# A change to a kernel

A Trainium2 kernel in Tile. Each change is traced through the code before it is run; then its result is given, and at the end why.

## The inputs

From the reference program:

~~~python
D_MODEL = 1024
BATCH = 1
SEQ = 2048
DEPTH = 1
HEAD_DIM = 64
N_ATTN_HEADS = 12
ATTN_WIDTH = N_ATTN_HEADS * HEAD_DIM
N_FOURIER_GROUPS = 4
FOURIER_GROUP_DIM = 64
FOURIER_WIDTH = N_FOURIER_GROUPS * FOURIER_GROUP_DIM
MIX_WIDTH = ATTN_WIDTH + FOURIER_WIDTH
IN_PROJ_WIDTH = 3 * ATTN_WIDTH + FOURIER_WIDTH
DILATED_PATTERNS = ((128, 1), (512, 4), (2048, 16))
N_REL_BUCKETS = 32
REL_MAX_DISTANCE = 1024
D_FF = 2816
CONV_WIDTH = 3
EPS = 1e-6
NEG_INF = -1e30
kernel_name = "hymba_dilated_fnet_convglu_block"
_first_inputs = setup_inputs
_narrow_inputs = setup_inputs
~~~

The reference program's inputs, by name, type and shape:

~~~text
x: float32 [1, 2048, 1024]
norm_mix_gain: float32 [1, 1024]
w_in: float32 [1, 1024, 2560]
attn_out_gain: float32 [1, 768]
rel_bias_table: float32 [32, 12]
fourier_w: float32 [1, 4, 64, 64]
fourier_b: float32 [1, 4, 64]
fourier_out_gain: float32 [1, 256]
w_out: float32 [1, 1024, 1024]
norm_ffn_gain: float32 [1, 1024]
w_gate: float32 [1, 1024, 2816]
w_val: float32 [1, 1024, 2816]
conv_w: float32 [1, 3, 2816]
conv_b: float32 [1, 2816]
w_down: float32 [1, 2816, 1024]
final_norm_gain: float32 [1024]
~~~

## The kernel

This version passes the check below. Parts that the changes do not touch are left out, as marked.

~~~python
import math
from contextlib import ExitStack
import numpy as np
import concourse.bass as bass
import concourse.tile as tile
import concourse.bass_isa as bass_isa
from concourse import mybir
F32 = mybir.dt.float32
F16 = mybir.dt.float16
BF16 = mybir.dt.bfloat16
I32 = mybir.dt.int32
AF = mybir.ActivationFunctionType
OP = mybir.AluOpType
AX = mybir.AxisListType.X
PSUM = bass.MemoryType.PSUM
DRAM = bass.MemoryType.DRAM
S = 2048
D = 1024
# ... lines 19 to 21 left out
KT = D // 128
# ... lines 23 to 31 left out
RW = HD + 2
# ... lines 33 to 78 left out
class Staged:
    def __init__(self, block, key, col, tag, queue):
        self.b, self.tag = block, tag
        self.st = block.wst.tile([128, KT, 256], F32, name="wst_v")
        n = IN_W if key == "w_in" else D
# ... lines 84 to 116 left out
class Block:
# ... lines 118 to 197 left out
    def run(self):
        tc, nc, io = self.tc, self.nc, self.io
        with ExitStack() as ctx:
# ... lines 201 to 204 left out
            self.x2_d = self.dram.tile([S, D], F32, name="x2_d")
            self.wst = ec(self.pool("wst", 2))
            with ExitStack() as mid:
# ... lines 208 to 214 left out
                self.gc = ctx.enter_context(self.pool("ga", 1))
# ... lines 216 to 225 left out
    def pool(self, name, bufs, space=None, **kw):
# ... lines 227 to 229 left out
    def gains(self, first):
# ... lines 231 to 243 left out
        yield
# ... lines 245 to 254 left out
        yield
# ... lines 256 to 266 left out
        yield
# ... lines 268 to 278 left out
    def mixer(self):
# ... lines 280 to 283 left out
        with ExitStack() as ctx:
# ... lines 285 to 289 left out
            pv = tc.alloc_tile_pool(name="pv", bufs=1, side="right", reuse_waits="tile")
# ... lines 291 to 311 left out
    def bias_load(self, xr):
        self.hot, tab = [], xr.tile([32, NH], F32, name="tab")
        self.dma(tab, self.io["rel_bias_table"])
        for j in range(3):
            t = xr.tile([128, D], F32, name="x", bufs=4)
# ... lines 317 to 330 left out
    def project(self, pv):
        nc, io, sm = self.nc, self.io, self.small
        xr = self.tc.alloc_tile_pool(name="xr", bufs=1, side="right", reuse_waits="tile")
        uT = self.uT = [self.fu.tile([128, 2, S], F16, name=f"uT{j}") for j in range(2)]
        rows, stat, W = {}, {}, {}
        def load(c, js=range(4), queue=nc.sync):
            for j in js:
                rows.setdefault(c, []).append(xr.tile([128, D], F32, name="x", bufs=4))
                queue.dma_start(rows[c][j], sub(io["x"], (4 * c + j) * 128 * D, [[D, 128], [1, D]]))
        def squares(c, js):
            if js[0] == 0:
                stat[c] = sm.tile([128, 4], F32, name="xss")
            for j in js:
                sq = xr.tile([128, D], BF16, name="sq")
                nc.scalar.activation(sq, rows[c][j], AF.Square, accum_out=stat[c][:, j:j + 1])
        def norm(c, js):
            r = self.rstd(stat[c][:, js[0]:js[-1] + 1], D, "xr", width=4)
# ... lines 348 to 354 left out
        def fourier_in(c, j):
            o, sl, js = self.mmtile(), slice(c * 512, (c + 1) * 512), slice(j * 128, (j + 1) * 128)
            w = W["f"]
# ... lines 358 to 366 left out
        next(gains)
# ... lines 368 to 372 left out
        next(gains)
# ... lines 374 to 376 left out
        next(gains)
# ... lines 378 to 397 left out
        def first_f():
            self.finv = self.const.tile([128, 1], F32, name="finv")
            nc.vector.tensor_copy(self.finv, wf.inv)
            wf.split(halves(W["f"]))
        def bound_f():
            W["f"] = xr.tile([128, 2, KT, 256], F16, name="wf")
            wf.bound(W["f"][:, 0]).root()
        def next_load():
            W["1"] = self.staged("w_in", 2 * AW + 256, "w1")
        def next_split():
            W["1"] = W["1"].split(halves(pv.tile([128, 2, KT, 256], F16, name="w_v")))
        gains = self.gains(False)
        at(0, "V", 0, bound_f, *(lambda k=k: half_turn(k, 1) for k in range(KT)))
        at(0, "V", 1, lambda: next(gains), lambda: self.qk_load(0), lambda: load(1), wf.scale, first_f)
        at(0, "V", 2, self.qk_bound)
        at(0, "V", 3, lambda: self.qk_scale(0), lambda: self.qk_split(0, False), lambda: self.qk_split(1), lambda: next(gains))
# ... lines 414 to 420 left out
        at(0, "U", 1, lambda: next(gains), lambda: self.channel_load(xr))
        at(1, "V", 1, lambda: self.channel_map(xr))
        at(2, "V", 1, lambda: self.fourier_tables(range(2)))
        for n, steps in ((0, ((1, "V", 0), (1, "V", 2), (1, "V", 3), (1, "Q", 2), (1, "Q", 8), (2, "V", 0), (2, "V", 2),
# ... lines 425 to 427 left out
            for a in steps:
                at(*a, lambda out=out: next(out))
        self.wo_steps = out
        at(2, "V", 3, next_load)
        at(2, "Q", 4, lambda: W["1"].top().unit())
        at(2, "Q", 8, lambda: W["1"].scale())
# ... lines 434 to 439 left out
        for c in range(4):
# ... lines 441 to 455 left out
            for q in range(16):
                next(qk)()
# ... lines 458 to 463 left out
        return W["1"]
# ... lines 465 to 534 left out
    def qk_units(self, p):
# ... lines 536 to 561 left out
        for c in range(S // 512):
            for i in range(2):
                for k in range(KT):
                    yield lambda c=c, i=i, k=k: part(c, i, k)
# ... lines 566 to 592 left out
        at = lambda n, fn: self.timers.setdefault(40 * p + n, []).append(fn)
# ... lines 594 to 631 left out
    def attention(self, hT):
# ... lines 633 to 635 left out
        for p in range(self.pairs):
# ... lines 637 to 639 left out
            for b in self.order(p):
                for R, groups, fin in self.batches(p, b):
                    for tiles, h, t0, done in groups:
                        for fn in self.timers.pop(self.G, []):
                            fn()
                        us = [u for u in (next(fill, None) for _ in range(self.share(p, count))) if u]
# ... lines 646 to 648 left out
                        if p + 2 == self.pairs and count == 40:
                            assert next(fill, None) is None
# ... lines 651 to 656 left out
                            next(self.fourier)
# ... lines 658 to 670 left out
    def batches(self, p, b):
        at = self.at
        if b == 0:
            for q4 in range(4):
                R = at.tile([128, 4, 2, RW], F32, name="R0", bufs=7)
# ... lines 676 to 681 left out
                yield R, groups, None
        elif b == 1:
            for rho in range(4):
                R = at.tile([128, 4, 2, RW], F32, name="R", bufs=4)
# ... lines 686 to 689 left out
                yield R, groups, lambda R=R, rho=rho: self.rows_dma(R, self.acc_d[1], p * S * 2 * RW, 2 * RW, 4, rho,
                                                                    0, slice(0, 3), 3, out=True)
        else:
            for g in range(4):
                R = at.tile([128, 4, 2, RW], F32, name="R", bufs=4)
                tiles = [(16, 4 * g + j, None) for j in range(4)]
                yield R, [(tiles, h, 0, h == 1) for h in range(2)], lambda R=R, g=g: self.dma(
# ... lines 697 to 759 left out
    def group(self, p, h, b, tiles, R, t0):
        nc, at, ps = self.nc, self.at, self.ps
# ... lines 762 to 813 left out
        def sums():
# ... lines 815 to 836 left out
        return scores, expo, turn, rest, sums, rows
# ... lines 838 to 849 left out
        nc, at, sm = self.nc, self.at, self.small
# ... lines 851 to 876 left out
    def channel_map(self, xr):
        nc, io, sm = self.nc, self.io, self.small
        ch, wb = self.ch, self.wb
        cwf = xr.tile([128, D], BF16, name="sq").bitcast(F32).rearrange("p (a b n) -> p a b n", a=2, b=2)
# ... lines 881 to 899 left out
    def fourier(self, uT, pv, w1):
# ... lines 901 to 911 left out
        G = fp.tile([128, 16, 256], F32, name="G")
        X = [G[:, r] for r in range(9)]
        Y = [None] + [G[:, 8 + r] for r in range(1, 8)]
        A, B, M = OP.add, OP.subtract, OP.mult
# ... lines 916 to 935 left out
        def gather(i):
            g, r = gs.pop(i), R[i]
            if i == 0:
                stt(X[0], fb, self.kap[:, 1:2], g[:, :256], op0=M, op1=A)
            elif i == 1:
                nc.scalar.activation(X[8], g[:, :256], AF.Copy)
                tt(X[0], X[0], X[8], op=A)
                stt(X[8], X[8], -2.0, X[0], op0=M, op1=A)
# ... lines 944 to 946 left out
            else:
                m = gs.pop("m")
                tt(X[r], g[:, :256], m[:, :256], op=A)
                tt(Y[r], g[:, 256:], m[:, 256:], op=B)
                r = 8 - r
                if r in (1, 2, 3):
                    tt(X[r], X[r], X[8 - r], op=A)
                    stt(X[8 - r], X[8 - r], -2.0, X[r], op0=M, op1=A)
                    tt(Y[r], Y[r], Y[8 - r], op=B)
                    stt(Y[8 - r], Y[8 - r], 2.0, Y[r], op0=M, op1=A)
# ... lines 957 to 967 left out
        for i in range(-1, 16):
# ... lines 969 to 984 left out
            for n, fn in ((1, lambda: next(wo)), (3, w2_load), (5, lambda: next(wo)), (7, lambda: w2[0].top().unit()),
                          (9, lambda: next(wo)), (11, lambda: w2[0].scale()), (13, w2_split)):
                if i == n:
                    fn()
        dft = self.dft16(fp, X, Y)
        norm = {}
        def more():
            if next(dft, None):
# ... lines 993 to 1003 left out
        for n in range(len(vs)):
# ... lines 1005 to 1012 left out
            if n == 14:
# ... lines 1014 to 1017 left out
                yield "rows"
            if n == 18:
                yield "loaded"
        for fn in todo:
            fn()
    def dft16(self, fp, X, Y):
# ... lines 1024 to 1027 left out
        A, B, M = OP.add, OP.subtract, OP.mult
# ... lines 1029 to 1044 left out
        E, M1, M2, M3 = X[:5], Y[1], Y[2], Y[3]
# ... lines 1046 to 1050 left out
        yield
# ... lines 1052 to 1060 left out
        yield
        ends(2, C2, S2)
        ends(6, b, M2)
        O0, O1, O2, O3 = X[8], X[7], X[6], X[5]
        P1, P2, P3, Y4 = Y[7], Y[6], Y[5], Y[4]
# ... lines 1066 to 1073 left out
        yield
# ... lines 1075 to 1085 left out
        yield
# ... lines 1087 to 1119 left out
    def out_weights(self, pool, n):
        nc, sm = self.nc, self.small
        if n == 0:
            self.p_d = self.dram.tile([S, D], F32, name="p_d")
            self.wo_d = self.dram.tile([128, 2, KT, D], F16, name="wo_d")
# ... lines 1125 to 1127 left out
        yield
        for i in range(2):
            st[i].top(am[:, i:i + 1])
            if i == 0:
                yield
        nc.vector.tensor_tensor(am[:, 0:1], am[:, 0:1], am[:, 1:2], op=OP.max)
        m = self.all_max(am[:, 0:1], "wo")
        yield
# ... lines 1136 to 1140 left out
        yield
        for i in range(4):
# ... lines 1143 to 1146 left out
            yield
    def fourier_out(self):
# ... lines 1149 to 1155 left out
        def load(t):
            out[t] = self.wst.tile([128, KT, 256], F32, name="wst_v").rearrange("p (j k) n -> p j (k n)", j=2)
            self.dma(out[t], sub(io["x"], t * 128 * D, [[D, 128], [128 * D, 2], [1, D]]))
        def part(t, n):
# ... lines 1160 to 1168 left out
            if n == 1 and t % 2 == 1:
                src = out.pop(t0)
                self.after(1, lambda: self.dma(sub(self.p_d, t0 * 128 * D, [[D, 128], [128 * D, 2], [1, D]]), src))
        load(0)
        yield
        for t in range(16):
            for n in range(2):
                yield lambda t=t, n=n: part(t, n)
            if t == 3:
                self.wo = self.wp.tile([128, 2, 6, D], F16, name="wo")
# ... lines 1179 to 1216 left out
    def out_proj(self):
# ... lines 1218 to 1220 left out
        with ExitStack() as ctx:
# ... lines 1222 to 1225 left out
            gain = op.tile([128, D], F32, name="gain")
            self.dma(gain, sub(io["norm_ffn_gain"], 0, [[0, 128], [1, D]]))
            def load(n):
                x = op.tile([128, D], F32, name="x2", bufs=3)
                self.tok_dma(x, n, self.p_d, D, queue=nc.scalar)
# ... lines 1231 to 1239 left out
            def h_square(n, ss):
                self.tok_dma(xs[n], n, self.x2_d, D, out=True, queue=nc.scalar)
                st[n] = op.tile([128, 2, D], F16, name="hst", bufs=2)
                nc.scalar.activation(st[n][:, 0].bitcast(BF16), xs[n], AF.Square, scale=D ** -0.5, accum_out=ss)
            def h_norm(n, r):
                hs[n] = h = op.tile([128, D], F32, name="h2", bufs=2)
# ... lines 1246 to 1255 left out
            load(0)
            load(1)
            for n in range(N + 1):
                if n + 3 < N:
                    self.m_load(n + 3)
                if n < N:
                    products(n, 0)
                    products(n, 1)
                if n in (4, 7, 9, 10, 11, 12):
                    self.W0 = next(w0)
                if n:
                    add(n - 1, 1)
                ss = sm.tile([128, 2], F32, name="mss")
                cols = slice(0 if n + 2 < N else 1, 2 if n else 1)
                if n + 2 < N:
                    self.m_square(n + 2, ss[:, 0:1])
                if n:
                    h_square(n - 1, ss[:, 1:2])
                r = self.rstd(ss[:, cols], 1, "xr", width=2)
                tt(r, r, self.ginv[:, 4 + cols.start:4 + cols.stop], op=OP.mult)
                if n:
                    h_norm(n - 1, r[:, cols.stop - cols.start - 1:cols.stop - cols.start])
                if n + 2 < N:
                    self.m_parts(n + 2, r[:, 0:1])
                if n < N:
                    add(n, 0)
                if n:
                    parts(st[n - 1], hs[n - 1])
                if n + 2 < N:
                    self.m_turn(n + 2)
                if n:
                    h_turn(n - 1)
                if n + 2 < N:
                    load(n + 2)
        self.wp.release()
    def glu(self):
        tc, nc, io = self.tc, self.nc, self.io
        H = S // 2
        self.a_d = self.dram.tile([NF, 128, S], F32, name="a_d")
        self.a_max = self.gc.tile([128, 3, NF], F32, name="a_max")
        nc.vector.memset(self.a_max[:, 2], 0.0)
        self.wmax = self.gc.tile([128, NF], F32, name="wmax")
        self.winv = self.gc.tile([128, NK], F32, name="winv")
        self.wscl = self.gc.tile([128, NK], F32, name="wscl")
        h = self.h2T
        with ExitStack() as ctx:
            ec = ctx.enter_context
            T = ec(self.pool("T", 1, side="right")).tile([128, 3, 2, 4, H], F16, name="T")
            gp = self.gp = ec(self.pool("gp", 1))
            ps = self.psC = ec(self.pool("psC", 1, PSUM))
            B = {"11": h[:, :, 0:4, :H], "12": h[:, :, 0:4, H:], "21": h[:, :, 4:8, :H], "22": h[:, :, 4:8, H:]}
            B.update(T1=T[:, 0], T2=T[:, 1], T3=T[:, 2], T4=B["12"])
            self.A1 = gp.tile([128, 7, 2, 4, 128], F16, name="A1")
            W = {0: self.W0, 1: [*self.glu_weights(1, True)][-1]}
            def prod(n, a, b, first=True, last=True, again=False, halves=None):
                for cs in ((0,), (1,)) if halves else ((0, 1),):
                    n = halves[cs[0]] if halves else n
                    for k in range(4):
                        for (x, y) in ((0, 0), (0, 1), (1, 0)):
                            for c in cs:
                                sl = slice(c * 512, (c + 1) * 512)
                                nc.tensor.matmul(bank[n][:, sl], A[:, a, x, k], B[b][:, y, k, sl],
                                                 start=first and k == 0 and (x, y) == (0, 0),
                                                 stop=last and k == 3 and x == 1, skip_group_check=again)
            go, ga = [ec(self.pool(n, 1)) for n in ("go", "gact")]
            sums = self.h_sums(ga, B)
            add, sub_ = OP.add, OP.subtract
            tt_ = nc.vector.tensor_tensor
            weights = lambda j: [*self.glu_weights(j, j < 2)][-1]
            past = None
            for j in range(NF):
                gt, val = [go.tile([128, S], F32, name=n) for n in ("gt", "val")]
                bank = {n: ps.tile([128, H], F32, name=n) for n in "XYZW"}
                A, inv = W.pop(j)
                if j < 2:
                    for b1, b2, col in (("11", "21", "XZ"), ("12", "22", "YW")):
                        for n, a, b in ((col[0], 0, 1), (col[1], 3, 2)):
                            prod(n, a, b1, last=False)
                            prod(n, b, b2, first=False)
                    if past:
# ... lines 1336 to 1344 stand in the diff
                u1, u2 = gt[:, H:], val[:, H:]
                prod("X", 0, "11")
                p1 = ga.tile([128, H], F32, name="p1")
                nc.scalar.activation(p1, bank["X"], AF.Copy)
                past()
                if j == 2:
                    self.down_scale(gp, 1)
                if end:
                    self.down_scale(gp, j)
                prod("Y", 4, "T2")
# ... lines 1355 to 1360 stand in the diff
                else:
                    W[j + 1] = weights(j + 1)
                prod("Z", 3, "T1")
                tt_(u1, bank["Z"], u1, op=add)
                if end:
                    self.gate(j, t, gt, cw, 0, H - 1)
                else:
                    self.down_scale(gp, j)
                prod("W", 6, "22")
                tt_(u1, bank["W"], u1, op=add)
                if not end:
                    past = self.glu_act(ga, j, gt, val, inv)
                    prod("Y", 5, "T3", first=False, again=True)
                    tt_(u2, bank["Y"], p1, op=add)
                    prod("W", 2, "T4")
                    tt_(val[:, :H], u2, bank["W"], op=sub_)
                    tt_(u2, bank["Z"], u2, op=add)
                    continue
                self.gate(j, t, gt, cw, H - 1, S)
                nc.scalar.activation(t[:, H:], t[:, H:], AF.Copy, scale=inv[:, 1:2])
                prod("Y", 5, "T3", first=False, again=True)
                tt_(u2, bank["Y"], p1, op=add)
                tt_(p1, bank["Z"], u2, op=add)
                nc.gpsimd.tensor_tensor(p1, p1, t[:, H:], op=OP.mult)
                bank["V"] = ps.tile([128, H], F32, name="X")
                prod("W", 2, "T4", halves="WV")
                for c in range(2):
                    sl = slice(c * 512, (c + 1) * 512)
                    tt_(val[:, sl], u2[:, sl], bank["WV"[c]][:, sl], op=sub_)
                    self.value(j, c, t, val, inv, sl, sl)
                self.at0 = [self.half() for i in range(2)]
                for i in range(2):
                    self.dma(self.at0[i], self.a_d[NK * i][:, :512])
                self.value(j, 2, None, p1, inv, slice(0, H), slice(H, S))
    def h_sums(self, ga, B):
        nc = self.nc
        H = S // 2
        v, g = nc.vector.tensor_tensor, nc.gpsimd.tensor_tensor
        A_, S_ = OP.add, OP.subtract
        b = [{n: [B[n][:, y, k] for y in range(2)] for n in B} for k in range(4)]
        def diff(t, x, y):
            d = ga.tile([128, H], F32, name="p1")
            v(t, x[0], y[0], op=S_)
            g(d, x[1], y[1], op=S_)
            v(t, t, d, op=A_)
            return t
        def out(dst, t, eng):
            nc.scalar.activation(dst[0], t, AF.Copy)
            eng(dst[1], t, dst[0], op=S_)
        def two():
# ... lines 1411 to 1416 stand in the diff
            v(t2, t2, b[k]["22"][1], op=A_)
            out(b[k]["T2"], t2, v)
            out(b[k]["T1"], t1, g)
        yield
        for n, x, y, eng in (("T3", "22", "12", v), ("T4", "T2", "21", g)):
# ... lines 1422 to 1428 stand in the diff
        for i, key, k0, n in ((0, "w_gate", 0, 8), (2, "w_val", 4, 4), (3, "w_val", 0, 4)):
            nc.sync.dma_start(f[:, i:i + n // 4].rearrange("p s (k n) -> p (s k) n", n=128),
                              sub(io[key], k0 * 128 * DFF + j * 128, [[DFF, 128], [128 * DFF, n], [1, 128]]))
        yield
        am = sm.tile([128, 2], F32, name="am_g")
        for i in range(2):
            nc.vector.tensor_reduce(am[:, i:i + 1], f[:, 2 * i:2 * i + 2].rearrange("p s n -> p (s n)"), axis=AX,
                                    op=OP.max, apply_absolute_value=True)
            yield
        am = self.all_max(am, "wg", 2)
        yield
        s, inv = self.pow2(am, 12, "wg", 2, reduced=True)
        nc.vector.tensor_scalar(inv, inv, self.ginv[:, 3:4], None, op0=OP.mult)
        for i in range(2):
            nc.vector.tensor_scalar(f[:, 2 * i:2 * i + 2], f[:, 2 * i:2 * i + 2], s[:, i:i + 1], None, op0=OP.mult)
        yield
        A = (self.A1 if j % 2 else self.A0)
        if plain:
            self.parts(A[:, :4], f)
        else:
            g = self.wst.tile([128, KT, 256], F32, name="wst_v").rearrange("p (s k) n -> p s (k n)", s=4)
            tt = nc.vector.tensor_tensor
            tt(g[:, 0], f[:, 3], f[:, 2], op=OP.add)
            tt(g[:, 1], g[:, 0], f[:, 0], op=OP.subtract)
            tt(g[:, 2], f[:, 0], f[:, 3], op=OP.subtract)
            tt(g[:, 3], f[:, 1], g[:, 1], op=OP.subtract)
            self.parts(A[:, :3], f[:, :3])
            self.parts(A[:, 3:], g)
        yield A, inv
    def parts(self, dst, src):
        hi, lo = [dst[:, :, x].rearrange("p s k n -> p s (k n)") for x in range(2)]
        self.nc.scalar.activation(hi, src, AF.Copy)
        self.nc.gpsimd.tensor_tensor(lo, src, hi, op=OP.subtract)
    def half(self):
        return self.gc.tile([128, 512], F32, name="half", bufs=3)
    def conv_w(self, j, inv):
        cw = self.small.tile([128, 3], F32, name="cw3")
        self.nc.vector.tensor_scalar(cw, self.vec[:, R_CW + j:R_CB:NF], inv[:, 0:1], None, op0=OP.mult)
        return cw
    def gate(self, j, t, gt, cw, a, b):
        nc = self.nc
        stt = nc.vector.scalar_tensor_tensor
        nc.scalar.activation(t[:, a:b], gt[:, a:b], AF.Identity, scale=cw[:, 1:2],
                             bias=self.vec[:, R_CB + j:R_CB + j + 1])
        a1, b1 = max(a, 1), min(b, S - 1)
        stt(t[:, a1:b], gt[:, a1 - 1:b - 1], cw[:, 0:1], t[:, a1:b], op0=OP.mult, op1=OP.add)
        stt(t[:, a:b1], gt[:, a + 1:b1 + 1], cw[:, 2:3], t[:, a:b1], op0=OP.mult, op1=OP.add)
        nc.scalar.activation(t[:, a:b], t[:, a:b], AF.Silu)
    def value(self, j, x, t, v, inv, sl, tok):
        nc = self.nc
        if t is not None:
            nc.vector.scalar_tensor_tensor(v[:, sl], v[:, sl], inv[:, 1:2], t[:, tok], op0=OP.mult, op1=OP.mult)
        nc.vector.tensor_reduce(self.a_max[:, x, j:j + 1], v[:, sl], axis=AX, op=OP.max, apply_absolute_value=True)
        self.dma(self.a_d[j][:, tok], v[:, sl])
    def glu_act(self, go, j, gt, val, inv):
        t = go.tile([128, S], F32, name="act", bufs=2)
        self.gate(j, t, gt, self.conv_w(j, inv), 0, S)
        def rest():
            for x in (1, 0):
                hs = slice(x * S // 2, (x + 1) * S // 2)
                self.value(j, x, t, val, inv, hs, hs)
        return rest
    def down_scale(self, gp, j):
        nc = self.nc
        st = gp.tile([128, D], F32, name="dws")
        nc.sync.dma_start(st, sub(self.io["w_down"], j * 128 * D, [[D, 128], [1, D]]))
        nc.vector.tensor_reduce(self.wmax[:, j:j + 1], st, axis=AX, op=OP.max, apply_absolute_value=True)
        if j == NF - 1:
            m = self.small.tile([128, NK], F32, name="am_d")
            nc.vector.tensor_tensor(m, self.wmax[:, :NK], self.wmax[:, NK:], op=OP.max)
            s, inv = self.pow2(m, 12, "wd", NK)
            nc.vector.tensor_copy(self.winv, inv)
            nc.vector.tensor_copy(self.wscl, s)
    def down_load(self, k):
        f = self.wst.tile([128, KT, 256], F32, name="wst_v").rearrange("p (s k) n -> p s (k n)", s=4)
        self.dma(f.rearrange("p (i s) n -> p i (s n)", i=2),
                 sub(self.io["w_down"], k * 128 * D, [[D, 128], [NK * 128 * D, 2], [1, D]]))
        return f
    def down_parts(self, k, f, o, b12):
        for d, src in ((o[:, 0], f[:, 0]), (b12, f[:, 1]), (o[:, 1:3], f[:, 2:])):
# ... lines 1509 to 1540 left out
    def down(self):
        tc, nc, io, sm = self.tc, self.nc, self.io, self.small
        with ExitStack() as ctx:
# ... lines 1544 to 1583 left out
            def x_tile(t):
                x = dp.tile([128, D], F32, name="xd", bufs=2)
                self.dma(x, sub(self.x2_d, t * 128 * D, [[D, 128], [1, D]]))
# ... lines 1587 to 1592 left out
            def scale(ss, xs):
                r = self.rstd(ss, D, "xr")
                for i, x in enumerate(xs):
                    stt(x, x, r[:, i:i + 1], fg, op0=OP.mult, op1=OP.mult)
            def store(ts, xs):
                for t, x in zip(ts, xs):
                    self.dma(sub(io["out"], t * 128 * D, [[D, 128], [1, D]]), x)
# ... lines 1600 to 1622 left out
            for k in range(NK):
                for i in range(2):
# ... lines 1625 to 1638 left out
                    if i == 0 and k + 1 < NK:
                        b12[k + 1] = other().bitcast(F16).rearrange("p (x n) -> p x n", x=2)
                        w[k + 1] = dp.tile([128, 7, 2, 512], F16, name=f"wd{k + 1}")
                        g = dp.tile([128, 4, 512], F32, name="sums")
                        self.down_sums(fs[k + 1], g)
                        self.down_parts(k + 1, fs.pop(k + 1), w[k + 1], b12[k + 1])
                    elif i == 0:
# ... lines 1646 to 1648 left out
                        fg = dp.tile([128, 4, 512], F32, name="sums").rearrange("p s n -> p (s n)")[:, :D]
                        self.dma(fg, sub(io["final_norm_gain"], 0, [[0, 128], [1, D]]))
# ... lines 1651 to 1698 left out
            def combine(p, d):
                p1, p6, p7, p5, p3, p2, p4 = p
                onto = lambda d, q, v, s=unit: stt(d, q, s, v, op0=OP.mult, op1=OP.add)
                u, v, z, y = d
                nc.scalar.activation(u, p1, AF.Copy, scale=unit)
# ... lines 1704 to 1711 left out
            def last(t, x, p):
                lo, hi = slice(0, 512), slice(512, 1024)
                x2, x1 = x
                p1, p6, p7, p5, p3, p2, p4 = p
# ... lines 1716 to 1719 left out
                nc.scalar.activation(u, p1, AF.Copy, scale=unit)
# ... lines 1721 to 1739 left out
                r = self.rstd(sv, D, "xr")
# ... lines 1741 to 1743 left out
                for sl, q in ((hi, nc.sync), (lo, nc.scalar)):
                    for i, xi in enumerate((x2, x1)):
                        q.dma_start(sub(io["out"], (t + i) * 128 * D + sl.start, [[D, 128], [1, 512]]), xi[:, sl])
# ... lines 1747 to 1772 left out
def kernel(**inputs):
# ... lines 1774 to 1782 left out
    io["out"] = nc.dram_tensor("out", (1, S, D), F32, kind="ExternalOutput").ap()
# ... lines 1784 to 1786 left out
~~~

## The check

Each version is built for the chip and then run in the instruction-level simulator with its race detector on. The run must end, and the outputs must be finite and agree with the reference within bounds. A version can fail by a data race, a semaphore race, a deadlock, NaN or inf, wrong values, a read of memory that it has not written, or a refusal by the build. The simulator fills memory that was never written with NaN and refuses most reads of bytes that still belong to an earlier tile. Tile gives a tile its slot at its first write; tiles of one tag take their slots in the order in which the code first writes them, while other ready work may be reordered; a deadlock over slots is found when the kernel is built. The race detector takes semaphore waits and drains, with what follows from them, as order. Queue order serves between TensorE's matmuls and transposes, except in the row-tile case below; on another engine it does not order a compute instruction's write after an earlier compute instruction's read, whatever the distance. It also counts as data races, when nothing orders them, two engines on one PSUM bank and 32-partition quadrant, reads included; two matmuls from different row tiles of one tiling mode into one bank and quadrant; and two Pool instructions in which different Q7 cores both read or both write the same 16 partitions, the cores being counted from each operand's start partition. A wait on an engine's compute instruction covers its earlier compute instructions. Most reads of SBUF or PSUM bytes last written under another tensor's name are refused, padding included.

## Change 1, to the kernel above

~~~diff
--- before.py
+++ after.py
@@ -1336,9 +1336,12 @@
                         past()
                         W[2] = weights(2)
                         self.down_scale(gp, 0)
-                    next(sums)
-                    for n, d in (("X", gt[:, :H]), ("Z", val[:, :H]), ("Y", gt[:, H:]), ("W", val[:, H:])):
+                    for i, n, d in ((0, "X", gt[:, :H]), (0, "Z", val[:, :H]), (1, "Y", gt[:, H:]), (0, "W", val[:, H:])):
+                        if i:
+                            next(sums)
                         nc.scalar.activation(d, bank[n], AF.Copy)
+                    if j == 0:
+                        next(sums)
                     past = self.glu_act(ga, j, gt, val, inv)
                     continue
                 end = j == NF - 1
@@ -1355,6 +1358,8 @@
                 tt_(u1, bank["Y"], p1, op=add)
                 prod("X", 1, "21", first=False, again=True)
                 nc.scalar.activation(gt[:, :H], bank["X"], AF.Copy)
+                if j == 2:
+                    next(sums)
                 if end:
                     self.down_first()
                     t, cw = ga.tile([128, S], F32, name="act", bufs=2), self.conv_w(j, inv)
@@ -1411,6 +1416,8 @@
             t = ga.tile([128, S], F32, name="act", bufs=2)
             return t[:, :H], t[:, H:]
         for k in range(4):
+            if k == 3:
+                yield
             t1, t2 = two()
             diff(t1, b[k]["12"], b[k]["11"])
             v(t2, b[k]["22"][0], t1, op=S_)
@@ -1422,7 +1429,7 @@
             for k in range(0, 4, 2):
                 for i, t in enumerate(two()):
                     out(b[k + i][n], diff(t, b[k + i][x], b[k + i][y]), eng)
-        yield
+            yield
     def glu_weights(self, j, plain):
         nc, io, sm = self.nc, self.io, self.small
         f = self.wst.tile([128, KT, 256], F32, name="wst_v").rearrange("p (s k) n -> p s (k n)", s=4)
~~~

### Trace

1. The diff in order.
- Hunk 1 (`j < 2`): `next(sums)` moves from before the four evacuations to just before "Y", and `j == 0` gets a second call after the loop. It touches banks X, Z, Y, W and `gt`/`val`.
- Hunk 2: at `j == 2` a `next(sums)` follows the evacuation of X into `gt[:, :H]`. It touches tags `act` (bufs 2) and `p1` (no `bufs` given, pool `ga` opened with 1).
- Hunk 3: a `yield` before `k == 3`.
- Hunk 4: the last `yield` moves inside `for n, x, y, eng`.

2. Is the generator resumed the right number of times? Its yields are: before k=3; after the k loop; after T3; after T4. The calls are two at j=0, one at j=1, one at j=2. So j=0 runs k=0,1,2 and then k=3, j=1 runs T3, and j=2 runs T4. Four calls meet four yields, so no StopIteration arises, and T4 is not left unwritten.

3. Is every operand written before its first product? For j=2 the products read "11", T2, "21", T1, "22", T3, T4. T1 and T2 are complete for all four k at j=0, and T3 at j=1. `prod("W", 2, "T4")` comes after the new call in the text, so Tile records a read after that write. At j=21 nothing more is produced.

4. T4 is `B["12"]`, so it overwrites h. Who still needs the old "12"? `diff(t1, b[k]["12"], b[k]["11"])` ran at j=0, T3 used "22" and "12" at j=1, and `prod` used "12" at j=0 and 1. From j=2 no product names "12" except as T4. T4 itself reads T2 and "21", neither overwritten. Delaying the overwrite is harmless to the values.

5. Hunk 1's evacuations: is a bank reused too soon? X, Z, Y, W are still copied by ScalarE in that order, and the sums touch only SBUF. The next j's bank tiles need these reads finished, and Tile holds them. `glu_act` still follows all four copies. At j=1 `past()` comes before T3, so the previous `act` is consumed before two more are demanded.

6. Tag `act` at j=2. `past()` consumes j=1's tile before the new call. `two()` then takes two tiles, for k=0 and k=2, and `glu_act` takes a third. Two slots hold the first pair; the third follows a release that depends only on T4 work. This closes provided T4 can proceed.

7. Tag `p1` at j=2 is the awkward place. `nc.scalar.activation(p1, bank["X"], AF.Copy)` fills its one slot. The new call runs `g(d, x[1], y[1], op=S_)` with d of that same tag, while `tt_(u2, bank["Y"], p1, op=add)` still has to read p1 later in the text. Does d wait for something that itself waits for d?

8. Follow that last reader. It needs bank Y after `prod("Y", 5, "T3", first=False, again=True)`, which needs T3 (j=1), weights A, and `tt_(u1, bank["Y"], p1, op=add)` finished with Y. None names T4. It writes `u2 = val[:, H:]`, whose slot frees once j=1's `past()` has stored its tile; that is earlier work too. TensorE work in front of it (X with "21", Z with T1, W with "22") reads neither d nor T4. "22" is k rows 4 to 7 and T4 writes rows 0 to 3, in separate contiguous slices.

9. Does `glu_act` stand between? Its `act` tile is held behind T4's tiles, so `gate` waits. Yet the `u2` add reads neither `t` nor `gt`, only Y and p1. `weights(3)` and `down_scale` likewise make no `p1` demand. So the reader is ready while d is blocked, and Tile may schedule it earlier than the stalled VectorE `v(t, t, d, op=A_)`. After it p1 is released, each d follows in turn, T4 completes, and `prod("W", 2, "T4")` runs. The graph has no cycle, though program order taken literally would lock.

10. Legality and races. The GpSimd operands are SBUF only, as the Trainium skill's PSUM page requires, since GpSimd cannot reach PSUM. All these operands start at partition 0, so core shares match. New orders are Tile's semaphores. Tile sizes and tags are unchanged, so no space grows.

11. Weighing: data order, yield counts and `act` slots close. The riskiest new access is d's write to the single `p1` slot at j=2. It closes on `tt_(u2, bank["Y"], p1, op=add)` depending on T3 and never on T4, given that ready work may pass a blocked instruction. A slot deadlock at build is the remaining risk; the forecast is a pass.

Verdict before the run: it passes the check (chance of passing: 69 in 100).

### Result

The version deadlocked.

~~~text
DeadlockException: Deadlock detected!
Tile p1_16151 (needed by I-16153, InstTensorTensor from kernel.py::1409) is waiting for a slot of tag 'p1' (without tag= or offset=, a tile's tag is its name) of pool 'gact' (bufs=1); all of that tag's slots are held by p1_16089.
If the tiles on a line above must be live at the same time, raise bufs= for their tag or give some of them another tag.
  line 1791, in kernel: with tile.TileContext(nc) as tc:
~~~

## Trying a fix

The message says `p1_16151`, first written by I-16153 at line 1409, finds the one slot of `p1` held by `p1_16089`. Counting from the diff's headers, 1409 is `g(d, x[1], y[1], op=S_)`. The holder is the tile filled from bank X at `j == 2`: two `prod` calls of 24 matmuls fit between the numbers. Hunk 2's `next(sums)` asks for `d` while `tt_(u2, bank["Y"], p1, op=add)` is still to come. Step 7 saw this; steps 8 and 9 trusted the reader to pass. It did not; the message does not name what held it. A repair must put `d` after that last read and before `prod("W", 2, "T4")`; only that gap satisfies both without another slot.

~~~diff
--- before.py
+++ after.py
@@ -1359,6 +1359,4 @@
                 prod("X", 1, "21", first=False, again=True)
                 nc.scalar.activation(gt[:, :H], bank["X"], AF.Copy)
-                if j == 2:
-                    next(sums)
                 if end:
                     self.down_first()
@@ -1378,4 +1376,6 @@
                     prod("Y", 5, "T3", first=False, again=True)
                     tt_(u2, bank["Y"], p1, op=add)
+                    if j == 2:
+                        next(sums)
                     prod("W", 2, "T4")
                     tt_(val[:, :H], u2, bank["W"], op=sub_)
~~~

Every reader of the `p1` tile from bank X now precedes the first `d`, so the slot is released without T4, and T4 still precedes its product. The new risk is `act`: `glu_act` at `j == 2` holds one of two slots until `past()` at `j == 3`. Each T4 pair takes one tile through `two()`, and the second can follow the first in the other slot. No space is added and the four yields still meet four calls, so a pass is likely. Chance of passing: 90 in 100.

The patched version passed the check.

The pass confirms that asking for `d` after the last read of `p1` removes the deadlock; the patched version was not run on a chip. "only that gap satisfies both" is too strong: a call before the copy from bank X into `p1` would also keep the two apart. The patch cures the fault, but asks for T4 only just before `prod("W", 2, "T4")`.

## Why change 1 failed

The check's message gives the rule: a tile waits while all slots of its tag are held, and tiles that must be live at the same time need more `bufs` or another tag. What kept the old tile's last reader from being placed is not named.

In the kernel before the change, the sums ran at `j < 2`, where the main path holds no `p1`.

On a chip. The build stops while the instructions are being ordered, so no program exists and nothing reaches a chip.

The trace in hindsight. Steps 7 and 8 reached the exact place; step 9 closed it wrongly: "So the reader is ready while d is blocked, and Tile may schedule it earlier". That ready work may be reordered was taken as a promise that this reader would be. Step 9 itself granted that "program order taken literally would lock", then let the doubt go.

Step 11's "It closes on" therefore rested on freedom of the scheduler rather than on a line that releases the slot before `d`. The patched version supplies that order in the text.

Steps 2 to 4 hold: the yield counts, the T4 overwrite and its consumers are sound. The printed data dependencies alone do not exhibit a full cycle, so step 8's chain is not refuted line by line; the build did stop.

To carry over. When a call that allocates scratch is moved into a new place, check whether a tile of the same tag is live there, written above and read below. Where such tiles hold all the slots of the tag, do not count on the scheduler lifting an old tile's last read over the new tile's first write.
